# A change to a kernel

A Trainium2 kernel in raw Bass. Each change is traced through the code before it is run; then its result is given, and at the end why.

## The inputs

From the reference program:

~~~python
D_MODEL = 1024
BATCH = 1
SEQ = 256
DEPTH = 2
DEC_BATCH = 1
DEC_SEQ = 64
PAST_LEN = 512
CHUNK = 64
N_MLSTM_LAYERS = (DEPTH + 1) // 2
N_POOL_LAYERS = DEPTH // 2
MLSTM_HEADS = 4
MLSTM_HEAD_DIM = D_MODEL // MLSTM_HEADS
POOL_WINDOWS = (2, 4, 8, 16)
POOL_GROUP = D_MODEL // len(POOL_WINDOWS)
POOL_STATE = max(POOL_WINDOWS) - 1
N_MEM = 256
XATTN_HEADS = 4
XATTN_HEAD_DIM = D_MODEL // XATTN_HEADS
PEER_HEADS = 8
PEER_N_KEYS = 128
PEER_EXPERTS = PEER_N_KEYS * PEER_N_KEYS
PEER_QUERY_DIM = 256
PEER_HALF = PEER_QUERY_DIM // 2
PEER_TOPK = 16
PEER_BLOCK = 256
EPS = 1e-6
kernel_name = "streaming_mlstm_pool_peer_step"
F32 = jnp.float32
_drawn_inputs = setup_inputs
def setup_inputs(seed: int = 0) -> dict:
    key = jax.random.key(seed)
    ks = iter(jax.random.split(key, 40))
    D, H, dh = D_MODEL, MLSTM_HEADS, MLSTM_HEAD_DIM
    def nrm(shape, scale=1.0):
        return jax.random.normal(next(ks), shape, F32) * scale
    def gain(shape):
        return 1.0 + 0.02 * jax.random.normal(next(ks), shape, F32)
    return {
        "x_prompt": nrm((BATCH, SEQ, D)),
        "x_sample": nrm((DEC_BATCH, DEC_SEQ, D)),
        "state_mlstm_C": nrm((N_MLSTM_LAYERS, DEC_BATCH, H, dh, dh), 0.1),
        "state_mlstm_n": nrm((N_MLSTM_LAYERS, DEC_BATCH, H, dh), 0.1),
        "state_mlstm_m": nrm((N_MLSTM_LAYERS, DEC_BATCH, H)),
        "state_pool": nrm((N_POOL_LAYERS, DEC_BATCH, POOL_STATE, D)),
        "cache_mem_k": nrm((DEPTH, DEC_BATCH, N_MEM, XATTN_HEADS, XATTN_HEAD_DIM)),
        "cache_mem_v": nrm((DEPTH, DEC_BATCH, N_MEM, XATTN_HEADS, XATTN_HEAD_DIM)),
        "mem_prompt": nrm((BATCH, N_MEM, D)),
        "g_mix": gain((DEPTH, D)),
        "w_mlstm_in": nrm((N_MLSTM_LAYERS, D, 4 * D + 2 * H), D ** -0.5),
        "b_mlstm_i": nrm((N_MLSTM_LAYERS, H), 0.1),
        "b_mlstm_f": jnp.linspace(3.0, 6.0, H, dtype=F32)[None, :] + nrm((N_MLSTM_LAYERS, H), 0.1),
        "g_mlstm_head": gain((N_MLSTM_LAYERS, D)),
        "w_mlstm_out": nrm((N_MLSTM_LAYERS, D, D), D ** -0.5),
        "w_pool": nrm((N_POOL_LAYERS, len(POOL_WINDOWS), POOL_GROUP, POOL_GROUP), POOL_GROUP ** -0.5),
        "s_pool": gain((N_POOL_LAYERS, D)),
        "g_xattn": gain((DEPTH, D)),
        "g_mem": gain((DEPTH, D)),
        "w_xq": nrm((DEPTH, D, D), D ** -0.5),
        "w_xk": nrm((DEPTH, D, D), D ** -0.5),
        "w_xv": nrm((DEPTH, D, D), D ** -0.5),
        "w_xo": nrm((DEPTH, D, D), D ** -0.5),
        "g_ffn": gain((DEPTH, D)),
        "w_peer_q": nrm((DEPTH, D, PEER_HEADS * PEER_QUERY_DIM), D ** -0.5),
        "peer_keys": nrm((DEPTH, PEER_HEADS, 2, PEER_N_KEYS, PEER_HALF), PEER_HALF ** -0.5),
        "peer_u": nrm((DEPTH, PEER_EXPERTS, D), D ** -0.5),
        "peer_v": nrm((DEPTH, PEER_EXPERTS, D), PEER_HEADS ** -0.5),
        "g_final": gain((D,)),
    }
def setup_inputs(seed=0):
    import zlib
    import numpy as np
    out = dict(_drawn_inputs(seed))
    spreads = {}
    factors = {'s_pool': 2.821, 'g_xattn': 3.929, 'g_mem': 2.836, 'g_final': 2.733}
    for name, (base, spread) in spreads.items():
        noise = np.random.default_rng([zlib.crc32(name.encode()), seed]).standard_normal(out[name].shape)
        drawn = base * np.exp(spread * noise) if base else spread * noise
        out[name] = __import__('jax').numpy.asarray(drawn.astype(out[name].dtype))
    for name, factor in factors.items():
        out[name] = (out[name] * factor).astype(out[name].dtype)
    return out
~~~

## The kernel

This version passes the check below. Parts that the changes do not touch are left out, as marked.

~~~python
from contextlib import ExitStack
import numpy as np
import concourse.bass as bass
import concourse.mybir as mybir
F32, F32R, BF16, F16, U32 = mybir.dt.float32, mybir.dt.float32r, mybir.dt.bfloat16, mybir.dt.float16, mybir.dt.uint32
ALU, ACT, AX = mybir.AluOpType, mybir.ActivationFunctionType, mybir.AxisListType
P = 128
D = 1024
KD = D // P
TOK = 320
TILES = ((0, 128), (128, 128), (256, 64))
NP_ = 256
NS = 64
H = 4
DH = D // H
# ... lines 16 to 19 left out
NK = 128
TOPK = 16
NB = NK
AHEAD = 40
TURN_AT = 31
EXP_AT = 28
GB = 16
EARLY = AHEAD + GB
LATE = NB - EARLY
ROUNDS = LATE // 8
CATCH = EARLY // 8
# ... lines 31 to 34 left out
SLOTS = 8
SLOT_USES = [len(range(s, PICKS, SLOTS)) for s in range(SLOTS)]
STAGE_USES = [len(range(s, NGC, 3)) for s in range(3)]
GATE_UP = 32768.0
EPS = 1e-6
# ... lines 40 to 45 stand in the diff
    ("states", 8, 0), ("out", 6, 0),
    ("memT0", 4, 0), ("memk0", 4, 0), ("memv0", 4, 0), ("memkT0", 4, 0),
# ... lines 48 to 54 stand in the diff
    ("fold1", 2, 0),
]
DJ, AJ = {}, {}
_d = _a = 0
for _n, _dj, _aj in STAGES:
    DJ[_n], AJ[_n] = _d, _a
# ... lines 61 to 69 left out
FIRST_STEP, LAST_STEP = 12, 116
def steps_at(b):
    at = [min(PICKS, max(0, -(-PICKS * (n - FIRST_STEP) // (LAST_STEP - FIRST_STEP)))) for n in range(b, b + 2)]
    return range(*at)
GB_UBANKS = (2, 3)
DBANKS = (2, 3, 4, 5)
# ... lines 76 to 97 left out
    before = flat[flat.index((name, local)) - 1][0]
# ... lines 99 to 130 left out
def bands():
# ... lines 132 to 145 left out
        self.eng, self.sem, self.n, self.i, self.per, self.base = eng, sem, 0, None, 0, 0
# ... lines 147 to 170 left out
def build(nc, t_in, t_out):
    with ExitStack() as ctx:
        def sb(name, cols, dt=F32):
            return ctx.enter_context(nc.sbuf_tensor(name, [P, cols], dt))
        def sem(name):
            return ctx.enter_context(nc.semaphore(name))
# ... lines 177 to 188 left out
        small = sb("small", 64)
        arena = sb("arena", 23552)
        psum = ctx.enter_context(nc.psum_tensor("psum", [P, 8, 512], F32))
        def view(t, off, *dims):
            n = int(np.prod(dims))
            a = t[:, off:off + n]
            if len(dims) == 2:
                return a.rearrange("p (a b) -> p a b", b=dims[1])
            if len(dims) == 3:
                return a.rearrange("p (a b c) -> p a b c", b=dims[1], c=dims[2])
            if len(dims) == 4:
                return a.rearrange("p (a b c d) -> p a b c d", b=dims[1], c=dims[2], d=dims[3])
            return a
# ... lines 202 to 209 left out
        gain = view(gains, 0, 2, D)
# ... lines 211 to 216 left out
        eps_c, one_c = small[:, 15:16], small[:, 16:17]
# ... lines 218 to 241 left out
        R4 = view(arena, 13968, 6, TOK)
        wg = view(arena, 19112, KD, 2 * H)
# ... lines 244 to 253 left out
        mkT, mv_ = view(arena, 2560, KD, MEM), view(arena, 4608, 2, D)
        mk = view(arena, 6656, 2, D)
        skT, sv_ = view(arena, 8704, KD, MEM), view(arena, 10752, 2, D)
        probs = view(arena, 12800, H * 3, MEM)
        probsT = view(arena, 15872, 2, 2, TOK)
        memxs = [view(arena, at, 2, D) for at in (2560, 17152)]
# ... lines 260 to 266 stand in the diff
        cur, cur_s = view(arena, top0, 2, 2, NK), view(arena, top0 + 512, 2, NK)
        spare = view(arena, top0 + 768, 5, 2 * NK)
        v16, i16 = view(arena, top0 + 2048, 10, TOPK), view(arena, top0 + 2208, 10, TOPK).bitcast(U32)
        eq = arena[:, top0:top0 + 1024].bitcast(BF16).rearrange("p (q h k c) -> p q h k c", q=2, k=TOPK, c=TOPK)
        cand = view(arena, top0 + 2368, 5, TOPK * TOPK)
# ... lines 272 to 283 left out
        halves = arena[:, EARLY * NP_:EARLY * NP_ + 3 * 2 * 8 * P // 2].bitcast(F16).rearrange("p (b a t n) -> p b a t n", b=2, a=3, t=8)
# ... lines 285 to 296 left out
        x_loaded = [sem(f"x_loaded{t}") for t in range(3)]
        ident_loaded, tables_loaded, mix_loaded = sem("ident_loaded"), sem("tables_loaded"), sem("mix_loaded")
        w_loaded = [sem(f"w_loaded{s}") for s in range(2)]
        first_gain_loaded = sem("first_gain_loaded")
        gain_loaded = [sem(f"gain_loaded{s}") for s in range(2)]
        mem_loaded, cache_loaded, pool_loaded, prefix_loaded, keys_loaded = (
            sem(n) for n in ("mem_loaded", "cache_loaded", "pool_loaded", "prefix_loaded", "keys_loaded"))
        v_loaded = [sem(f"v_loaded{s}") for s in range(4)]
        g_loaded = [sem(f"g_loaded{s}") for s in range(3)]
        p_loaded = [sem(f"p_loaded{s}") for s in range(2)]
        g_stored = [sem(f"g_stored{s}") for s in range(3)]
        state_stored, mem_stored, pool_stored, y_stored = (
            sem(n) for n in ("state_stored", "mem_stored", "pool_stored", "y_stored"))
        d_filled, d_emptied, a_filled, a_emptied = (sem(n) for n in ("d_filled", "d_emptied", "a_filled", "a_emptied"))
        dve_step, dve_row_step, act_step = sem("dve_step"), sem("dve_row_step"), sem("act_step")
        init_done, std_ready, u_ready, mstd_ready, mu_ready = (
            sem(n) for n in ("init_done", "std_ready", "u_ready", "mstd_ready", "mu_ready"))
        gate_abs, gate_ln, gate_rows, m_ready, w_ready, mexp_ready = (
            sem(n) for n in ("gate_abs", "gate_ln", "gate_rows", "m_ready", "w_ready", "mexp_ready"))
        ws_arg, ws_ready, var_ready, sdev_ready, y_ready = (
            sem(n) for n in ("ws_arg", "ws_ready", "var_ready", "sdev_ready", "y_ready"))
        mx_ready, p_ready, pooled = (sem(n) for n in ("mx_ready", "p_ready", "pooled"))
        top_ready, exp_ready, picked_ready, oh_ready = (
            sem(n) for n in ("top_ready", "exp_ready", "picked_ready", "oh_ready"))
        w_hi_ready, w_lo_ready, quarter_used = (sem(n) for n in ("w_hi_ready", "w_lo_ready", "quarter_used"))
        vhi_ready, v_split, p_split, v_summed, acc_emptied, acc_copied = (
            sem(n) for n in ("vhi_ready", "v_split", "p_split", "v_summed", "acc_emptied", "acc_copied"))
        late_made, early_made, p_hi_ready, weighed_stored = (
            sem(n) for n in ("late_made", "early_made", "p_hi_ready", "weighed_stored"))
        acts_stored, idx_ready, rows_used = (sem(n) for n in ("acts_stored", "idx_ready", "rows_used"))
        acts_gathered = [sem(f"acts_gathered{g}") for g in range(4)]
        rows_gathered = [sem(f"rows_gathered{s}") for s in range(SLOTS)]
        turned_hi = sem("turned_hi")
        half_summed = sem("half_summed")
# ... lines 331 to 336 stand in the diff
        filled_sem = {"d": d_filled, "a": a_filled}
        def split_row(q, part):
            return w_pair[:, q // 2, part, (q % 2) * 2 * P:(q % 2 + 1) * 2 * P]
        def split_pair(q, part):
# ... lines 341 to 346 left out
        def p_block(b):
            return p_early[:, b, :] if b < EARLY else p_late[:, (b - EARLY) // 8 % 2, b % 8, :]
        def turned(stage, tiles):
            for k, (off, rows, q) in enumerate((off, rows, q) for off, rows in tiles for q in range(2)):
                n = DJ[stage] + k
                bank = psum[:, DBANKS[n % 4], :].rearrange("p (b c) -> p b c", c=P)[:, :, 0:rows]
# ... lines 353 to 356 left out
        def lower_group(eng, name, local, i):
            for q in range(4):
                raw, dst = chunk_quarter(name, local, i, q, 1)
                eng.wait_ge(w_hi_ready, i * 4 + (SPLIT[name, local][0] + q + 1))
                eng.tensor_tensor(dst, raw, chunk_quarter(name, local, i, q, 0)[1].bitcast(F32), ALU.subtract
                                  ).then_inc(w_lo_ready, 1)
        def quarter(block, m, q):
            return block[:, 2 * q:2 * q + 2, m * P:(m + 1) * P] if block.shape[-1] == 512 else block[:, m, 2 * q:2 * q + 2, :]
        def x_ready(norm, t):
# ... lines 366 to 372 stand in the diff
            return (acc_emptied, 4 * l + 2 * t + 2) if t < 2 else (d_emptied, DJ[f"fold{l}"] + 2)
        @block.sync
        def _(sp):
            for k, (off, rows) in enumerate(TILES):
                src = t_in["x_prompt"][0, off:off + rows] if k < 2 else t_in["x_sample"][0]
                sp.dma_start(x[0:rows, k, :], src).then_inc(x_loaded[k], 16)
                if k == 0:
                    sp.dma_start(gain[:, 0], t_in["gains"][0].partition_broadcast(P)).then_inc(first_gain_loaded, 16)
            flat = [(n, k) for n, cnt in WEIGHTS for k in range(cnt)]
            def chunk(stage, local, src):
                c = WC[stage] + local
                if c >= 2:
                    name, k = flat[c - 2]
                    sp.wait_ge(w_lo_ready, SPLIT[name, 0][0] + (16 * (k + 1) if name[0] != "U" else 8 * (k + 1)))
                    if name[0] == "U":
                        sp.wait_ge(v_split, NB * (int(name[1]) + 1))
                        sp.wait_ge(rows_used, PICKS * (int(name[1]) + 1))
                if c == 1:
                    sp.wait_ge(w_loaded[0], 16)
                sp.dma_start(W[c % 2], src).then_inc(w_loaded[c % 2], 16)
            def stage(name, src):
                for k in range(src.shape[0]):
                    chunk(name, k, src[k])
            stage("qk", t_in["w_qk"])
            stage("vo", t_in["w_vo"])
            stage("out", t_in["w_out"])
# ... lines 399 to 411 stand in the diff
                sp.dma_start(skT, t_in["cache_kT"][l].rearrange("(b p) m -> p b m", p=P)).then_inc(cache_loaded, 16)
                sp.dma_start(sv_, t_in["cache_v"][l].rearrange("(b p) d -> p b d", p=P)).then_inc(cache_loaded, 16)
                chunk(f"memk{l}", 1, t_in["w_xk"][l][1])
                stage(f"memv{l}", t_in["w_xv"][l])
                stage(f"xq{l}", t_in["w_xq"][l])
                stage(f"xo{l}", t_in["w_xo"][l])
                stage(f"pq{l}", t_in["w_pq"][l])
                U, V = t_in["peer_u"][l], t_in["peer_v"][l]
                for k in range(2):
                    sp.wait_ge(w_lo_ready, split_base(l, 4 * (3 + k)))
                    sp.dma_start(Ublk[k], U[k]).then_inc(w_loaded[k], 16)
                ubase = split_base(l, HP)
                with sp.Fori(0, (EARLY - 4) // 4) as i:
                    for s in range(2):
                        sp.wait_ge(w_lo_ready, i * 16 + (ubase + 8 * (s + 1)))
                        sp.dma_start(Ublk[s], U[i * 2 + (2 + s)]).then_inc(w_loaded[s], 16)
                def u_load(c):
                    sp.wait_ge(w_lo_ready, ubase + 8 * (c - 1))
                    sp.dma_start(Ublk[c % 2], U[c]).then_inc(w_loaded[c % 2], 16)
                def g_load(buffer, g):
                    sp.dma_start(g_ring[buffer], g_dram[l][:, :, g].rearrange("c j x -> j c x")).then_inc(g_loaded[buffer], 16)
# ... lines 433 to 439 left out
                for b in range(3):
                    sp.wait_ge(g_stored[b], 16 * STAGE_USES[b] * (l + 1))
                def v_load(b):
                    if b >= 4:
                        sp.wait_ge(v_split, NB * l + b - 3)
                    sp.dma_start(v_raw[b % 4], V[b // 2][:, b % 2]).then_inc(v_loaded[b % 4], 16)
# ... lines 446 to 454 left out
                for j in range(ROUNDS):
                    for q in range(4):
                        c = first + 2 + 4 * j + q
                        if first + 4 <= c < NB // 2:
                            u_load(c)
                        if q == 0 and 1 <= j < ROUNDS - 1:
                            sp.wait_ge(late_made, LATE * l + 8 * j)
                            g_load((j + 1) % 2, CATCH + j + 1)
                        if q == 2 and j + 1 < CATCH:
                            sp.wait_ge(early_made, EARLY * l + 8 * (j + 1))
# ... lines 465 to 470 stand in the diff
                            sp.wait_ge(late_made, LATE * (l + 1))
                            sp.wait_ge(weighed_stored, 16 * (LATE // 4) * (l + 1))
                        p_load((b - EARLY + 24) // 10)
                    if b >= EARLY + 12 and (b - EARLY) % 8 == 4 and k < ROUNDS:
                        sp.wait_ge(p_split, NB * l + EARLY + 8 * (k - 1))
                        p_load(k)
        @block.gpsimd
        def _(pool):
            pool.dma_start(ident, t_in["constants"][:, 0:P]).then_inc(ident_loaded, 16)
# ... lines 480 to 486 stand in the diff
            def lower_chunk(name, local, first=0):
                with pool.Fori(first, 4) as i:
                    lower_group(pool, name, local, i)
            lower_chunk("qk", 0)
            pool.dma_start(wg, t_in["w_gates"]).then_inc(mix_loaded, 16)
            pool.dma_start(b4[0:4, :], t_in["b_gates"]).then_inc(mix_loaded, 16)
            pool.wait_ge(init_done, 1)
            pool.dma_start(cst[:, P:], t_in["constants"][:, P:]).then_inc(tables_loaded, 16)
            pool.dma_start(m0c[:, 2, :], t_in["state_m"].partition_broadcast(P)).then_inc(mix_loaded, 16)
            lower_chunk("qk", 1)
            pool.dma_start(C_aug, t_in["state_Cn"].rearrange("(b p) e -> p b e", p=P)).then_inc(mix_loaded, 16)
# ... lines 498 to 510 left out
            for l in range(2):
                if l == 0:
                    gain_load(4)
                else:
                    pool.wait_ge(u_ready, 12)
                    pool.dma_start(t_out["pool_p"], u[P - POOLST:P, 1, :]).then_inc(pool_stored, 16)
                    pool.dma_start(t_out["pool_s"], u[NS - POOLST:NS, 2, :]).then_inc(pool_stored, 16)
# ... lines 518 to 527 left out
                pool.wait_ge(d_filled, DJ[f"sc{l}"] + 12)
                pool.dma_start(keysT, t_in["peer_keys"][l]).then_inc(keys_loaded, 16)
# ... lines 530 to 587 left out
            for place, t in enumerate(ORDER["final"]):
                off, rows = TILES[t]
                pool.wait_ge(u_ready, 18 + place + 1)
                dst = t_out["y_p"][off:off + rows] if t < 2 else t_out["y_s"]
# ... lines 592 to 597 left out
        def _(pe):
            def d_bank(n, i=None, per=0):
                if i is None:
                    if n >= 4:
                        pe.wait_ge(d_emptied, n - 3)
                else:
                    assert per % 4 == 0 and n >= 4
                    pe.wait_ge(d_emptied, i * per + (n - 3))
                return psum[:, DBANKS[n % 4], :]
# ... lines 607 to 626 left out
            def split_block(i, per, base, bank, filled=a_filled, quarters=range(4)):
                for q in quarters:
                    pe.wait_ge(w_lo_ready, at(i, 4 * per, base + q + 1))
                    for kk in range(2):
                        k = 2 * q + kk
                        hi, lo = split_pair(q, 0)[:, kk, :], split_pair(q, 1)[:, kk, :]
# ... lines 633 to 636 left out
            def feature_major(name, n_chunks):
                def pair(i):
# ... lines 639 to 645 left out
            def token_major(stage, name, local, tiles, bank_of=d_bank, filled=d_filled, jobs=DJ, base=0, folded=True):
                banks = [None] * len(tiles)
                for k in range(KD):
# ... lines 649 to 661 left out
                    for t, (off, rows) in enumerate(tiles):
                        hi = s_both[:, k, 0:NS] if rows == NS and folded else uT_hi[:, k, off:off + rows]
                        last = pe.matmul(banks[t][0:rows, :], hi, w_lo, start=False, stop=k == KD - 1,
                                         skip_group_check=True)
# ... lines 666 to 771 left out
            def memory(l):
# ... lines 773 to 780 left out
                for j in range(4):
# ... lines 782 to 786 left out
                    last.then_inc(d_filled, 1)
            def attend(l, norm):
# ... lines 789 to 792 left out
                for h in range(H):
                    pe.wait_ge(d_emptied, DJ[f"xq{l}"] + 2 * h + 2)
                    for t, (off, rows) in enumerate(TILES):
# ... lines 796 to 800 left out
                        last.then_inc(d_filled, 1)
                for n, h, k in av_order(l):
                    bank = d_bank(n)
                    if k < 2:
                        pe.wait_ge(p_ready, 12 * l + 3 * h + 3)
                        for t, (off, rows) in enumerate(TILES):
                            last = pe.transpose(bank[:, off:off + rows], probs[0:rows, 3 * h + t, k * P:(k + 1) * P],
                                                ident[0:rows, 0:rows])
                    else:
                        pe.wait_ge(d_emptied, av_pt_done(l, h))
                        c0 = (2 * h + k - 2) * P
                        for vv, a, z in ((mv_, 0, NP_), (sv_, NP_, TOK)):
                            for m in range(2):
                                last = pe.matmul(bank[:, a:z], vv[:, m, c0:c0 + P], probsT[:, h % 2, m, a:z],
                                                 start=m == 0, stop=m == 1)
                    last.then_inc(d_filled, 1)
# ... lines 817 to 822 stand in the diff
                ph, vh = phl[r % 3], vhl[r % 3]
                for t in range(2):
                    hi, lo = ph[:, t * P:(t + 1) * P], ph[:, NP_ + t * P:NP_ + (t + 1) * P]
                    for lhs, part in ((hi, 0), (hi, 1), (lo, 0)):
                        for n in range(2):
                            last = pe.matmul(psum[:, 2 + 2 * t + n, :], lhs, vh[:, part, n * 512:(n + 1) * 512],
# ... lines 829 to 834 stand in the diff
                pe.wait_ge(d_emptied, DJ[f"fn{l}"] + 6)
                pe.wait_ge(keys_loaded, 16 * (l + 1))
                for i in range(2):
                    for kind, m in PQ_ORDER:
                        if kind == "q":
                            split_block(i, 8, split_base(l, m), a_bank(AJ[f"pq{l}"] + m, i, 8))
                        else:
                            pe.wait_ge(a_emptied, i * 8 + (AJ[f"pq{l}"] + m + 1))
                            bank = d_bank(DJ[f"pq{l}"] + m, i, 8)
                            for t, (off, rows) in enumerate(TILES):
# ... lines 845 to 847 left out
                            last.then_inc(d_filled, 1)
# ... lines 849 to 854 left out
                for t, (off, rows) in enumerate(TILES[:2]):
# ... lines 856 to 859 left out
                    last.then_inc(d_filled, 1)
# ... lines 861 to 881 left out
                for n in range(4):
                    last = pe.matmul(psum[:, 2 + n, :], phl[0][:, 0:P], vhl[0][:, 0, 0:512], start=True, stop=False,
                                     skip_group_check=True)
                last.then_inc(v_summed, 2)
                with pe.Fori(0, LATE // 4) as i:
                    for r in range(4):
                        split_block(i, 4, split_base(l, HP + EARLY + r), a_bank(AJ[f"ur{l}"] + r, i, 4))
# ... lines 889 to 892 left out
                for n in range(2):
                    pe.wait_ge(acc_copied, 2 * l + n + 1)
                    pe.matmul(psum[0:NS, n, :], fold, acc_tmp[:, n, :], start=True, stop=True).then_inc(d_filled, 1)
                for b in range(120, NB):
                    v_block(l, b // 6, b % 6, b == NB - 1)
# ... lines 898 to 920 stand in the diff
        @block.scalar
        def _(act):
            step = Chain(act, act_step)
            def row_stats(norm, t):
                rows = TILES[t][1]
                sm, v = x_ready(norm, t)
                act.wait_ge(sm, v)
                step(act.activation(u[0:rows, t, :], x[0:rows, t, :], ACT.Square, accum_out=ss[0:rows, t:t + 1]))
                act.activation(std[0:rows, t:t + 1], ss[0:rows, t:t + 1], ACT.Sqrt, bias=eps_c[0:rows, :], scale=1.0 / D
                               ).then_inc(std_ready, 1)
            def norm_stats(norm):
                act.activation(small[:, 54:55], one_c, ACT.Sqrt)
                for t in ORDER[norm]:
                    row_stats(norm, t)
            def copy_transposes(stage, tiles):
                for n, before, bank, hi, lo in turned(stage, tiles):
                    act.wait_ge(d_filled, n + 1)
                    act.activation(hi, bank, ACT.Copy).then_inc(turned_hi, 1)
            def mem_stats(l):
# ... lines 940 to 949 stand in the diff
            def upper_chunk(name, local, part, behind=None):
                base, used, prev = SPLIT[name, local]
                after_rows = prev is not None and follows_rows(name, local)
                def group(i):
                    for q in range(4):
# ... lines 955 to 967 left out
                        raw, dst = chunk_quarter(name, local, i, q, 0)
                        act.activation(dst, raw, ACT.Copy).then_inc(w_hi_ready, 1)
# ... lines 970 to 1067 left out
            def peer(l):
# ... lines 1069 to 1156 left out
                def p_high(b):
                    if b < EARLY:
                        act.wait_ge(early_made, EARLY * l + b + 1)
# ... lines 1160 to 1162 left out
                    act.wait_ge(v_summed, (NB + 2) * l + max(b, 2))
                    act.activation(phl[b % 3][:, 0:NP_], p_block(b), ACT.Copy).then_inc(p_hi_ready, 1)
                def vhi(b):
                    act.wait_ge(v_loaded[b % 4], 16 * (NB // 4 * l + b // 4 + 1))
                    act.wait_ge(v_summed, (NB + 2) * l + max(b, 2))
                    act.activation(vhl[b % 3][:, 0, :], v_raw[b % 4], ACT.Copy).then_inc(vhi_ready, 1)
                def late_round(i, last=False):
                    for r in range(8):
# ... lines 1171 to 1179 left out
                        if r % 4 == 0:
                            act.wait_ge(acts_stored, i * 32 + 16 * (first_group + EARLY // 4 + group - 1))
                            if not (isinstance(i, int) and i == 0):
                                act.wait_ge(weighed_stored, i * 32 + 16 * (LATE // 4 * l + group - 1))
                        act.activation(s_act[:, buffer, r % 4, :], psum[:, ABANKS[n % 4], 0:TOK], ACT.Gelu).then_inc(a_emptied, 1)
                        if isinstance(i, int) and i == 0 and r == 0:
                            store_samples(EARLY // 4 - 1, 1, AJ[f"gb{l}"] + 5 * (GB - 1) + U_JOB + 1)
# ... lines 1187 to 1193 left out
                for b in range(1, NB):
                    p_high(b)
                    if b + 1 < NB:
                        vhi(b + 1)
            mem_stats(0)
            upper_chunk("out", 0, 1)
# ... lines 1200 to 1206 stand in the diff
                norm_stats(f"fn{l}")
                peer(l)
            norm_stats("final")
        @block.vector
        def _(dve):
            step = Chain(dve, dve_step)
            row_step = Chain(dve, dve_row_step)
            def full(n, i=None, per=0):
                dve.wait_ge(d_filled, n + 1 if i is None else i * per + (n + 1))
                return psum[:, DBANKS[n % 4], :]
            def scale_rows(norm, index, gidx, places=(0, 1, 2)):
                if gidx == 0:
                    dve.wait_ge(first_gain_loaded, 16)
                else:
                    dve.wait_ge(gain_loaded[gidx % 2], 16 * ((gidx + 1) // 2))
                for place in places:
                    t = ORDER[norm][place]
# ... lines 1224 to 1226 left out
                    dve.scalar_tensor_tensor(out=u[0:rows, t, :], in0=x[0:rows, t, :], scalar=rstd[0:rows, t:t + 1],
                                             in1=gain[0:rows, gidx % 2, :], op0=ALU.mult, op1=ALU.mult).then_inc(u_ready, 1)
            def empty_transposes(stage, tiles):
                for n, before, bank, hi, lo in turned(stage, tiles):
                    dve.wait_ge(turned_hi, before + 1)
                    dve.tensor_tensor(lo, bank, hi.bitcast(F32), ALU.subtract).then_inc(d_emptied, 1)
            def add_to_x(stage, halves=(0, 1)):
                for c in halves:
                    for t, (off, rows) in enumerate(TILES):
                        dst = x[0:rows, t, c * 512:(c + 1) * 512]
                        bank = full(DJ[stage] + 3 * c + t)
                        ins = dve.tensor_tensor(dst, bank[0:rows, :], dst, ALU.add)
                        if t == 2:
                            step(ins)
                            ins = dve.tensor_tensor(dst, bank[NS:2 * NS, :], dst, ALU.add)
                        ins.then_inc(d_emptied, 1)
# ... lines 1243 to 1274 left out
            for c in range(2):
                for t, (off, rows) in enumerate(TILES):
                    bank = full(DJ["v"] + 3 * c + t)
                    dst = v_aug[0:rows, t, 2 * c:2 * c + 2, 0:DH]
                    ins = dve.tensor_copy(dst, bank[0:rows, :].rearrange("p (h e) -> p h e", e=DH))
                    if t == 2:
                        step(ins)
                        ins = dve.tensor_tensor(dst, bank[NS:2 * NS, :].rearrange("p (h e) -> p h e", e=DH), dst, ALU.add)
# ... lines 1283 to 1297 left out
            for h in range(H):
                for t, (off, rows) in enumerate(TILES):
                    a, z = ((0, 128), (128, 384), (384, 448))[t]
                    ins = dve.tensor_reduce(rmax[0:rows, t, h:h + 1], wts[0:rows, h, a:z], AX.X, ALU.max)
# ... lines 1302 to 1308 left out
            def gate_gain(c, t):
                rows = TILES[t][1]
                dst = u[0:rows, t, c * 512:(c + 1) * 512]
# ... lines 1312 to 1332 left out
            for t, (off, rows) in enumerate(TILES):
                for q in range(2):
                    bank = full(n)
                    for hh in range(2):
                        h = 2 * q + hh
                        ins = dve.tensor_scalar(kw[0:rows, t, h * DH:(h + 1) * DH], bank[0:rows, hh * DH:(hh + 1) * DH],
# ... lines 1339 to 1346 left out
            for hh in range(H + 1):
# ... lines 1348 to 1352 left out
                if hh >= 1:
                    h = hh - 1
                    for t in range(2):
                        dve.tensor_copy(hn[:, t, h, :], full(n)[:, 0:VA]).then_inc(d_emptied, 1)
# ... lines 1357 to 1361 left out
                    dve.tensor_tensor(hn[0:NS, 2, h, :], full(n)[0:NS, 0:VA], qc_tmp[0:NS, h % 2, :], ALU.add).then_inc(d_emptied, 1)
# ... lines 1363 to 1371 left out
            step(dve.scalar_tensor_tensor(out=rinv, in0=hn[:, :, :, DH], scalar=-1.0, in1=hn[:, :, :, DH], op0=ALU.mult, op1=ALU.max))
            step(dve.tensor_tensor(rinv, rinv, emneg, ALU.max))
            step(dve.reciprocal(rinv, rinv))
            for t, (off, rows) in enumerate(TILES):
                for h in range(H):
                    ins = dve.bn_aggr(mv[0:rows, t, h, :], bnst[0:rows, 4 * t + h, :])
            step(ins)
            step(dve.tensor_tensor(sdev, mv[:, :, :, 1], rinv, ALU.mult))
            dve.tensor_tensor(sdev, sdev, rinv, ALU.mult).then_inc(var_ready, 1)
            dve.wait_ge(sdev_ready, 1)
            step(dve.reciprocal(srec, sdev))
            step(dve.tensor_tensor(srec, srec, rinv, ALU.mult))
            dve.scalar_tensor_tensor(out=nmean, in0=mv[:, :, :, 0], scalar=-1.0, in1=srec, op0=ALU.mult, op1=ALU.mult
                                     ).then_inc(norm_ready, 1)
            for t, (off, rows) in enumerate(TILES):
                for h in range(H):
                    y = hn[0:rows, t, h, 0:DH]
# ... lines 1389 to 1397 stand in the diff
                                             op0=ALU.mult, op1=ALU.mult).then_inc(mu_ready, 1)
            empty_transposes("yT", TILES)
            for b in range(KD):
                dve.scalar_tensor_tensor(out=C_aug[:, b, :], in0=C_aug[:, b, :], scalar=gstate[:, b // 2:b // 2 + 1],
                                         in1=full(DJ["states"] + b)[:, 0:VA], op0=ALU.mult, op1=ALU.add
                                         ).then_inc(d_emptied, 1)
            memory_rows(0)
            add_to_x("out")
            def memory(l):
# ... lines 1407 to 1409 left out
                for k, (name, c, dst) in enumerate(order):
                    if k < 3:
# ... lines 1412 to 1414 left out
                        for t in range(2):
                            dve.tensor_copy(dst[:, t, c * 512:(c + 1) * 512], full(DJ[name] + 2 * c + t)).then_inc(d_emptied, 1)
# ... lines 1417 to 1424 left out
            def attend(l, norm):
                empty_transposes(f"xn{l}", TILES)
                for m in range(8):
                    dve.tensor_copy(qT[:, m, :], full(DJ[f"xq{l}"] + m)[:, 0:TOK]).then_inc(d_emptied, 1)
# ... lines 1429 to 1434 left out
                for j in range(3 * H):
# ... lines 1436 to 1438 left out
                    dve.tensor_scalar(nmx[0:rows, j:j + 1], nmx[0:rows, j:j + 1], -DH ** -0.5, None, ALU.mult).then_inc(mx_ready, 1)
# ... lines 1440 to 1472 left out
            def choose(l):
# ... lines 1474 to 1518 left out
                for t in range(2):
                    dve.tensor_scalar(bits[:, t, 0].rearrange("p (h k) -> p h k", k=TOPK), pos_by_head[:, :, t, :], 4, None,
                                      ALU.logical_shift_right)
                    ins = dve.tensor_scalar(bits[:, t, 1].rearrange("p (h k) -> p h k", k=TOPK), pos_by_head[:, :, t, :], 15, None,
# ... lines 1523 to 1565 left out
            def peer(l, norm):
# ... lines 1567 to 1601 left out
                with dve.Fori(0, GB // 4) as i:
                    step.loop(i, 16)
                    for c in range(8):
# ... lines 1605 to 1614 left out
                        dve.tensor_tensor(spread(oh[:, half, 1]), spread(oh[:, half, 1]),
                                          gate_pairs[:, 1, tok, :].unsqueeze(2).to_broadcast(every), ALU.mult).then_inc(oh_ready, 1)
# ... lines 1617 to 1622 left out
                def p_low(b):
                    ph = phl[b % 3]
                    dve.wait_ge(p_hi_ready, NB * l + b + 1)
                    dve.tensor_tensor(ph[:, NP_:2 * NP_], p_block(b), ph[:, 0:NP_].bitcast(F32), ALU.subtract).then_inc(p_split, 1)
                def v_low(b):
                    dve.wait_ge(vhi_ready, NB * l + b + 1)
# ... lines 1629 to 1645 left out
                for b in range(1, NB):
                    p_low(b)
                    if b + 1 < NB:
                        v_low(b + 1)
                    for k in steps_at(b):
                        gather_step(l, k)
                    if b == LAST_STEP:
# ... lines 1653 to 1665 stand in the diff
                        dve.wait_ge(half_summed, l + 1)
                    else:
                        dve.wait_ge(v_summed, (NB + 2) * (l + 1))
                    for n in range(2):
                        dst = x[:, t, n * 512:(n + 1) * 512]
                        dve.scalar_tensor_tensor(out=dst, in0=psum[:, 2 + 2 * t + n, :], scalar=1.0 / GATE_UP, in1=dst,
                                                 op0=ALU.mult, op1=ALU.add).then_inc(acc_emptied, 1)
            memory(0)
# ... lines 1674 to 1694 stand in the diff
            scale_rows("final", 6, 10, (1, 2))
def av_order(l):
    n = DJ[f"av{l}"]
    for h in range(H + 1):
        for k in ((0, 1) if h < H else ()):
# ... lines 1700 to 1707 left out
OUTPUTS = {"y_p": (NP_, D), "y_s": (NS, D), "Cn_p": (D, VA), "m_p": (1, H), "pool_p": (POOLST, D),
           "mem_k": (2, MEM, D), "mem_v": (2, MEM, D), "Cn_s": (D, VA), "m_s": (1, H), "pool_s": (POOLST, D)}
def chunks(w):
    return np.ascontiguousarray(w.reshape(KD, P, -1, 512).transpose(2, 1, 0, 3))
# ... lines 1712 to 1742 left out
def kernel(**inputs):
# ... lines 1744 to 1747 left out
    t_in = {k: nc.dram_tensor(k, v.shape, F32, kind="ExternalInput").ap() for k, v in arrays.items()}
    t_out = {k: nc.dram_tensor(k, shape, F32, kind="ExternalOutput").ap() for k, shape in OUTPUTS.items()}
# ... lines 1750 to 1752 left out
~~~

## The check

Each version is built for the chip and then run in the instruction-level simulator with its race detector on. The run must end, and the outputs must be finite and agree with the reference within bounds. A version can fail by a data race, a semaphore race, a deadlock, NaN or inf, wrong values, a read of memory that it has not written, or a refusal by the build. The simulator fills memory that was never written with NaN and refuses most reads of bytes that still belong to an earlier tile.

## Change 1, to the kernel above

~~~diff
--- before.py
+++ after.py
@@ -40,6 +40,7 @@
 NEG = -1e30
 POOLW = (2, 4, 8, 16)
 POOLST = 15
+REACH = 16
 STAGES = [
     ("mixn0", 6, 0), ("qk", 16, 0), ("gates", 2, 0), ("v", 6, 0), ("cols", 1, 0), ("rb", 4, 0),
     ("o", 0, 6), ("sel", 1, 0), ("qkt", 12, 0), ("ktok", 6, 0), ("mix", 20, 0), ("statep", 8, 0), ("yT", 6, 0),
@@ -48,7 +49,7 @@
     ("xn0", 6, 0), ("xq0", 8, 0), ("sc0", 12, 0), ("av0", 16, 0), ("xo0", 6, 0),
     ("fn0", 6, 0), ("pq0", HP, HP), ("up0", 0, AHEAD), ("slot0", 2, 0), ("gb0", 0, 5 * GB), ("ur0", 0, LATE),
     ("fold0", 2, 0),
-    ("pool", 20, 0),
+    ("pool", 8, 0),
     ("memT1", 4, 0), ("memk1", 4, 0), ("memv1", 4, 0), ("memkT1", 4, 0),
     ("xn1", 6, 0), ("xq1", 8, 0), ("sc1", 12, 0), ("av1", 16, 0), ("xo1", 6, 0),
     ("fn1", 6, 0), ("pq1", HP, HP), ("up1", 0, AHEAD), ("slot1", 2, 0), ("gb1", 0, 5 * GB), ("ur1", 0, LATE),
@@ -260,7 +261,7 @@
         wpool = view(arena, 0, 4, 2, DH)
         bandp, bands_ = view(arena, 2048, 4, 2, NP_), view(arena, 4096, 4, NS)
         plT = view(arena, 4352, KD, TOK)
-        pool_tmp = view(arena, 8192, 2, DH)
+        pool_tmp = view(arena, 6912, 2, 512)
         pqT = view(arena, 0, KD, TOK)
         keysT = view(arena, 2560, HP, NK)
         top0 = AHEAD * NP_
@@ -331,6 +332,8 @@
         samples_paired = sem("samples_paired")
         norm_ready, z_ready = sem("norm_ready"), sem("z_ready")
         prefix_clear, zero_ready, u32_ready = sem("prefix_clear"), sem("zero_ready"), sem("u32_ready")
+        sample_band_filled, sample_band_copied, sample_pool_filled = (
+            sem(n) for n in ("sample_band_filled", "sample_band_copied", "sample_pool_filled"))
         block = ctx.enter_context(nc.Block())
         def at(i, per, n):
             return n if i is None else i * per + n
@@ -366,7 +369,7 @@
             if norm == "mix0":
                 return x_loaded[t], 16
             if norm in ("xn0", "xn1"):
-                return (d_emptied, DJ["out"] + 4 + t) if norm == "xn0" else (pooled, 9 + t + 1)
+                return (d_emptied, DJ["out"] + 4 + t) if norm == "xn0" else (pooled, (4, 6, 2)[t])
             if norm in ("fn0", "fn1"):
                 return d_emptied, DJ["xo" + norm[2]] + 4 + t
             l = 0 if norm == "mix1" else 1
@@ -399,13 +402,7 @@
             for l in range(2):
                 if l == 0:
                     sp.wait_ge(d_emptied, DJ["mix"] + 20)
-                else:
-                    sp.wait_ge(p_split, NB)
-                    sp.dma_start(wpool, t_in["w_pool"]).then_inc(pool_loaded, 16)
-                    sp.dma_start(arena[:, 2048:4352], t_in["bands"]).then_inc(pool_loaded, 16)
-                    sp.wait_ge(prefix_clear, 1)
-                    sp.dma_start(u[NS:NS + POOLST, 2, :], t_in["state_pool"]).then_inc(prefix_loaded, 16)
-                sp.dma_start(memxs[l], t_in["mem_prompt"].rearrange("(b p) d -> p b d", p=P)).then_inc(mem_loaded, 16)
+                    sp.dma_start(memxs[0], t_in["mem_prompt"].rearrange("(b p) d -> p b d", p=P)).then_inc(mem_loaded, 16)
                 chunk(f"memk{l}", 0, t_in["w_xk"][l][0])
                 if l == 0:
                     sp.wait_ge(state_stored, 64)
@@ -465,6 +462,17 @@
                             g_load(2, j + 1)
                 for b in range(4, NB):
                     v_load(b)
+                    if l == 0 and b == 116:
+                        sp.wait_ge(p_split, 17)
+                        sp.dma_start(arena[:, 2048:4352], t_in["bands"]).then_inc(pool_loaded, 16)
+                    if l == 0 and b == 118:
+                        sp.dma_start(wpool, t_in["w_pool"]).then_inc(pool_loaded, 16)
+                    if l == 0 and b == 122:
+                        sp.wait_ge(prefix_clear, 1)
+                        sp.dma_start(u[NS:NS + POOLST, 2, :], t_in["state_pool"]).then_inc(prefix_loaded, 16)
+                    if l == 0 and b == 124:
+                        sp.wait_ge(p_split, EARLY + 64)
+                        sp.dma_start(memxs[1], t_in["mem_prompt"].rearrange("(b p) d -> p b d", p=P)).then_inc(mem_loaded, 16)
                     k = (b - EARLY - 4) // 8 + 1
                     if b in (EARLY - 24, EARLY - 14):
                         if b == EARLY - 24:
@@ -480,7 +488,7 @@
             def gain_load(k):
                 if k >= 2:
                     sm, v = {"mix0": (u_ready, 3), "head": (y_ready, 12), "mem0": (mu_ready, 2), "xn0": (u_ready, 6),
-                             "fn0": (u_ready, 9), "mix1": (u_ready, 12), "spool": (pooled, 12),
+                             "fn0": (u_ready, 9), "mix1": (u_ready, 12), "spool": (pooled, 6),
                              "mem1": (mu_ready, 4), "xn1": (u_ready, 15)}[GAINS[k - 2]]
                     pool.wait_ge(sm, v)
                 pool.dma_start(gain[:, k % 2], t_in["gains"][k].partition_broadcast(P)).then_inc(gain_loaded[k % 2], 16)
@@ -817,6 +825,15 @@
                 pe.wait_ge(d_emptied, DJ[f"av{l}"] + 16)
                 for c in range(2):
                     token_major(f"xo{l}", f"xo{l}", c, TILES, base=3 * c)
+            def sample_bands():
+                pe.wait_ge(pool_loaded, 32)
+                pe.wait_ge(prefix_loaded, 16)
+                pe.wait_ge(u_ready, 10)
+                pe.wait_ge(acc_copied, 2)
+                for b in range(KD):
+                    last = pe.matmul(psum[:, 6, b * NS:(b + 1) * NS], u[:, 2, b * P:(b + 1) * P], bands_[:, b // 2, :],
+                                     start=True, stop=True)
+                last.then_inc(sample_band_filled, 1)
             def v_block(l, i, r, last_block=False):
                 pe.wait_ge(p_split, i * 6 + (NB * l + r + 1))
                 pe.wait_ge(v_split, i * 6 + (NB * l + r + 1))
@@ -829,6 +846,8 @@
                                              start=False, stop=False, skip_group_check=True)
                     if last_block and t == 0:
                         last.then_inc(half_summed, 1)
+                        if l == 0:
+                            sample_bands()
                 last.then_inc(v_summed, 1)
             def peer(l, norm):
                 u_transposes(f"fn{l}", norm)
@@ -898,23 +917,34 @@
             memory(0)
             attend(0, 1)
             peer(0, 2)
-            pe.wait_ge(pool_loaded, 32)
-            pe.wait_ge(prefix_loaded, 16)
-            pe.wait_ge(u_ready, 12)
-            for b in range(KD):
-                bank = d_bank(DJ["pool"] + b)
-                for s in range(2):
-                    pe.matmul(bank[:, 0:NP_], u[:, s, b * P:(b + 1) * P], bandp[:, b // 2, s, :], start=s == 0, stop=s == 1)
-                pe.matmul(bank[:, NP_:TOK], u[:, 2, b * P:(b + 1) * P], bands_[:, b // 2, :], start=True, stop=True
-                          ).then_inc(d_filled, 1)
-            for g in range(4):
-                pe.wait_ge(d_emptied, DJ["pool"] + 2 * g + 2)
-                for t, (off, rows) in enumerate(TILES):
-                    bank = d_bank(DJ["pool"] + KD + 3 * g + t)
+            def pool_groups(bank, t, pair):
+                off, rows = TILES[t]
+                for g in (2 * pair, 2 * pair + 1):
                     for c in range(2):
-                        last = pe.matmul(bank[0:rows, 0:DH], plT[:, 2 * g + c, off:off + rows], wpool[:, g, c, :],
-                                         start=c == 0, stop=c == 1)
+                        last = pe.matmul(bank[0:rows, g % 2 * DH:(g % 2 + 1) * DH], plT[:, 2 * g + c, off:off + rows],
+                                         wpool[:, g, c, :], start=c == 0, stop=c == 1)
+                return last
+            pe.wait_ge(sample_band_copied, 1)
+            pe.wait_ge(d_emptied, DJ["fold0"] + 2)
+            for pair in range(2):
+                pool_groups(psum[:, pair, :], 2, pair).then_inc(sample_pool_filled, 1)
+            pe.wait_ge(acc_emptied, 4)
+            for t in range(2):
+                pe.wait_ge(u_ready, 11 + t)
+                for q in range(2):
+                    bank = d_bank(DJ["pool"] + 2 * t + q)
+                    for b in range(4 * q, 4 * q + 4):
+                        lo = b % 4 * P
+                        last = pe.matmul(bank[:, lo:lo + P], u[:, t, b * P:(b + 1) * P], bandp[:, b // 2, t, t * P:(t + 1) * P],
+                                         start=True, stop=t == 0, skip_group_check=True)
+                        if t == 1:
+                            last = pe.matmul(bank[:, lo:lo + REACH], u[:, 0, b * P:(b + 1) * P], bandp[:, b // 2, 0, P:P + REACH],
+                                             start=False, stop=True, skip_group_check=True)
                     last.then_inc(d_filled, 1)
+            for t in range(2):
+                pe.wait_ge(d_emptied, DJ["pool"] + 2 * t + 2)
+                for pair in range(2):
+                    pool_groups(d_bank(DJ["pool"] + 4 + 2 * t + pair), t, pair).then_inc(d_filled, 1)
             memory(1)
             attend(1, 4)
             peer(1, 5)
@@ -940,10 +970,11 @@
                 if l == 0:
                     act.wait_ge(y_ready, 12)
                 else:
-                    act.wait_ge(d_filled, DJ["pool"] + 8)
-                    act.wait_ge(pool_stored, 32)
+                    act.wait_ge(d_filled, DJ["pool"] + 4)
                 act.wait_ge(mem_loaded, 16 * (l + 1))
                 for t in range(2):
+                    if l and t:
+                        act.wait_ge(pool_stored, 32)
                     step(act.activation(u[:, t, :], memxs[l][:, t, :], ACT.Square, accum_out=mss[:, t:t + 1]))
                     act.activation(mstd[:, t:t + 1], mss[:, t:t + 1], ACT.Sqrt, bias=eps_c, scale=1.0 / D
                                    ).then_inc(mstd_ready, 1)
@@ -1200,7 +1231,18 @@
             upper("out", 1)
             for l in range(2):
                 if l:
-                    norm_stats("mix1")
+                    act.activation(small[:, 54:55], one_c, ACT.Sqrt)
+                    row_stats("mix1", 2)
+                    act.wait_ge(sample_band_filled, 1)
+                    act.activation(plT[:, :, NP_:TOK], psum[:, 6, :].rearrange("p (b c) -> p b c", c=NS), ACT.Copy
+                                   ).then_inc(sample_band_copied, 1)
+                    row_stats("mix1", 0)
+                    row_stats("mix1", 1)
+                    for k in range(4):
+                        n, t, q = DJ["pool"] + k, k // 2, k % 2
+                        act.wait_ge(d_filled, n + 1)
+                        act.activation(plT[:, 4 * q:4 * q + 4, t * P:(t + 1) * P],
+                                       psum[:, DBANKS[n % 4], :].rearrange("p (b c) -> p b c", c=P), ACT.Copy).then_inc(d_emptied, 1)
                     mem_stats(1)
                 memory(l)
                 attend(l)
@@ -1389,9 +1431,11 @@
                     dve.wait_ge(z_ready, 4 * t + h + 1)
                     dve.tensor_tensor(y, y, u[0:rows, t, h * DH:(h + 1) * DH], ALU.mult).then_inc(y_ready, 1)
             def memory_rows(l):
-                gidx = 2 if l == 0 else 7
-                dve.wait_ge(gain_loaded[gidx % 2], 16 * ((gidx + 1) // 2))
                 for t in range(2):
+                    memory_row(l, t)
+            def memory_row(l, t):
+                    gidx = 2 if l == 0 else 7
+                    dve.wait_ge(gain_loaded[gidx % 2], 16 * ((gidx + 1) // 2))
                     dve.wait_ge(mstd_ready, 2 * l + t + 1)
                     step(dve.reciprocal(mrstd[:, t:t + 1], mstd[:, t:t + 1]))
                     dve.scalar_tensor_tensor(out=u[:, t, :], in0=memxs[l][:, t, :], scalar=mrstd[:, t:t + 1], in1=gain[:, gidx % 2, :],
@@ -1653,13 +1697,13 @@
                         dve.wait_ge(rows_used, PICKS * (l + 1))
                         for n in range(2):
                             dve.tensor_copy(acc_tmp[:, n, :], psum[:, 6 + n, :]).then_inc(acc_copied, 1)
+                    if l == 0 and b == LAST_STEP + 2:
+                        dve.memset(u[NS:P, 2, :], 0.0).then_inc(prefix_clear, 1)
                     if b == 125:
                         for n in range(2):
                             dst = x[0:NS, 2, n * 512:(n + 1) * 512]
                             full(DJ[f"fold{l}"] + n)
                             dve.tensor_tensor(dst, psum[0:NS, n, :], dst, ALU.add).then_inc(d_emptied, 1)
-                if l == 0:
-                    dve.memset(u[NS:P, 2, :], 0.0).then_inc(prefix_clear, 1)
                 scale_rows(*(("mix1", 3, 5) if l == 0 else ("final", 6, 10)), (0,))
                 for t in range(2):
                     if t == 0:
@@ -1674,21 +1718,34 @@
             attend(0, 1)
             peer(0, 2)
             scale_rows("mix1", 3, 5, (1, 2))
-            for b in range(KD):
-                dve.tensor_copy(plT[:, b, :], full(DJ["pool"] + b)[:, 0:TOK]).then_inc(d_emptied, 1)
+            def add_pooled(k, t, pair):
+                rows = TILES[t][1]
+                if t == 2:
+                    dve.wait_ge(sample_pool_filled, pair + 1)
+                    bank = psum[:, pair, :]
+                else:
+                    n = DJ["pool"] + 4 + 2 * t + pair
+                    dve.wait_ge(d_emptied, DJ["pool"] + 4)
+                    bank = full(n)
+                if k >= 2:
+                    dve.wait_ge(pooled, k - 1)
+                tmp, dst = pool_tmp[0:rows, k % 2, :], x[0:rows, t, pair * 512:(pair + 1) * 512]
+                ins = dve.tensor_tensor(tmp, bank[0:rows, :], gain[0:rows, 0, pair * 512:(pair + 1) * 512], ALU.mult)
+                if t == 2:
+                    step(ins)
+                else:
+                    ins.then_inc(d_emptied, 1)
+                    dve.wait_ge(d_emptied, n + 1)
+                dve.tensor_tensor(dst, dst, tmp, ALU.add).then_inc(pooled, 1)
             dve.wait_ge(gain_loaded[0], 16 * 3)
-            for g in range(4):
-                if g == 3:
-                    memory_rows(1)
-                for t, (off, rows) in enumerate(TILES):
-                    n = DJ["pool"] + KD + 3 * g + t
-                    if 3 * g + t >= 2:
-                        dve.wait_ge(pooled, 3 * g + t - 1)
-                    tmp, dst = pool_tmp[0:rows, (3 * g + t) % 2, :], x[0:rows, t, g * DH:(g + 1) * DH]
-                    dve.tensor_tensor(tmp, full(n)[0:rows, 0:DH], gain[0:rows, 0, g * DH:(g + 1) * DH], ALU.mult
-                                      ).then_inc(d_emptied, 1)
-                    dve.wait_ge(d_emptied, n + 1)
-                    dve.tensor_tensor(dst, dst, tmp, ALU.add).then_inc(pooled, 1)
+            add_pooled(0, 2, 0)
+            add_pooled(1, 2, 1)
+            add_pooled(2, 0, 0)
+            memory_row(1, 0)
+            add_pooled(3, 0, 1)
+            memory_row(1, 1)
+            add_pooled(4, 1, 0)
+            add_pooled(5, 1, 1)
             memory(1)
             attend(1, 4)
             peer(1, 5)
~~~

### Trace

1. Hunks in order.
- Constants: `REACH = 16`. `("pool", 8, 0)` replaces 20, so every later DJ falls by 12.
- Views: `pool_tmp` moves to arena 6912..7936, shape 2x512.
- Semaphores: three new ones, `sample_band_filled`, `sample_band_copied`, `sample_pool_filled`.
- `x_ready`: xn1 waits `pooled` at (4, 6, 2)[t].
- sync: the bands, wpool, prefix and `memxs[1]` loads move into the layer 0 V loop at b = 116, 118, 122, 124; the `p_split` NB wait goes.
- gpsimd: the spool gain wait becomes `pooled` 6.
- PE: `sample_bands` (bank 6) inside the last v_block; the pool stage is rebuilt on banks 0, 1 and DBANKS.
- scalar: `mem_stats` waits change; it now fills plT.
- vector: `memory_row`, an earlier memset of `u[NS:P, 2]`, and `add_pooled`.

2. Stage count. 20-8 = 12 is a multiple of 4, so `DBANKS[n % 4]` keeps its phase for all later stages and their loops. New jobs: 4 band jobs (t, q) plus 4 group jobs (t, pair) = 8. The sample jobs use their own semaphores. The count agrees.

3. Is arena 2048..4352 free when the bands load? P blocks are 256 columns, so this range is blocks 8..16. `sp.wait_ge(p_split, 17)` means `p_low` has finished blocks 0..16, and each `p_low` waits for `p_high`. wpool at 0..2048 is blocks 0..7, covered by the same wait earlier in the same program. The two loads add 32, and `sample_bands` waits for 32. Both are complete at that value.

4. Does the prefix load follow the memset? DVE clears `u[NS:P, 2]` at b = 118 and increments `prefix_clear`; sync waits for 1, then writes rows 64..78. Sync reaches this after `v_load(122)`, which waits `v_split` 119, reached by `v_low(118)` during DVE's b = 117. DVE's own b = 118 needs V block 119, issued earlier, and P round 7, also issued earlier. No cycle there. Does anything use `u[64:128, 2]` at b = 118? The gather rows are done at LAST_STEP through `rows_used`. `acc_tmp`, read by the fold until b = 125, is declared in a line left out; printed lines show no overlap with u.

5. `memxs[1]`, arena 17152..19200, loads after `p_split` 120. Blocks 112..119 use late buffer (112-56)//8 % 2 = 1; blocks 120..127 use buffer 0. So the load is safe if its range avoids buffer 0. The `p_late` view is left out. The last P load, at b = 116, is k = 8 and targets buffer 0. The printed wait matches buffer 1 being dead.

6. Removing `p_split` NB also exposes skT and sv_, arena 8704..12800, which are early blocks 34..49. The layer 1 chunk before them waits `v_split` NB (when its predecessor is a U chunk), and sync has already waited `p_split` 120. Blocks 34..49 are finished.

7. `sample_bands`. Order on PE: last block t = 0, `half_summed`, then waits `u_ready` 10, `acc_copied` 2 and the loads. `u_ready` 10 comes from DVE `scale_rows(... (0,))`, before its `half_summed` wait; it needs scalar's `row_stats("mix1", 2)`, which waits `d_emptied` fold0+2, reached at b = 125. DVE then adds t = 0 and waits `v_summed`, which PE signals after the sample matmuls. No engine in this circle waits backwards.
Bank 6 was last read by the DVE copy into `acc_tmp`; `acc_copied` 2 orders it. Eight outputs of 64 columns fill 512, each start and stop in one matmul. Clearing bits leaves finished data alone, as the Trainium skill's PSUM page says. Banks 2..5 keep their open sums.

8. Scalar copies bank 6 to plT columns 256..319 after `sample_band_filled`. plT, 4352..6912, is P blocks 17..26; PE's last block had waited `p_split` NB, so all readers are done. The copy increments `sample_band_copied`, which PE awaits before reading plT and long before bank 6 returns to the a jobs.

9. Sample groups: PE waits `d_emptied` fold0+2, so DVE has left banks 0 and 1. Per bank, g even fills 0..255 and g odd fills 256..511, 64 rows. The second start clears bits of a finished group only. DVE reads after `sample_pool_filled` pair+1.

10. Prompt bands: `acc_emptied` 4 frees banks 2..5. With mix1 order 2, 0, 1 (the explicit scalar order), `u_ready` 11 is tile 0 and 12 is tile 1. For t = 0 the matmul uses band source 0, columns 0..127. For t = 1, b = 5, lo = 128: source 1 writes 128 columns with start, setting bits; source 0 then adds to the first 16. Could the start for b = 6 damage b = 5? It clears bits after b = 5 is complete. Longest window 16 reaches 15 tokens back, so outputs 128..142 suffice. A causal tile 0 needs nothing from source 1. Values hold.

11. Job semaphores. Scalar increments `d_emptied` from fold0+2 to pool+4, each after its `d_filled`. k = 0: q = 0 copies plT 0..3; k = 3 copies plT 4..7 of t = 1. PE waits pool+2 for t = 0, pool+4 for t = 1. Could DVE's increments mix with scalar's? `dve.wait_ge(d_emptied, DJ["pool"] + 4)` precedes the first, so the count has one owner at a time. PE job pool+4 waits pool+1, and pool+7 waits pool+4, both met.

12. `add_pooled`: k = 0, 1 are samples; `step(ins)` orders tmp. k = 2 waits `pooled` 1, freeing tmp 0; k = 5 waits 4, freeing tmp 1. x tile 0's read follows PE's `acc_emptied` 4 through `d_filled`. tmp at 6912..7936 overlaps only finished P blocks, and lies inside mk (6656..8704), which is written after these adds. Final pooled: t2 by 2, t0 by 4, t1 by 6, matching `(4, 6, 2)`. Gain slot 0 holds spool (48) and is replaced at `pooled` 6.

13. `mem_stats(1)`: tile 0 of u is overwritten after `d_filled` pool+4, when all band matmuls are done; tile 1 additionally waits `pool_stored` 32. Only tiles 1 and 2 are stored. `memory_row(1, 0)` waits `mstd_ready` 3, which depends on nothing later on DVE; gain 7 comes after `u_ready` 12, already reached. No deadlock. The xn1 square of tile 0 needs `pooled` 4, which follows `memory_row(1, 0)`; PE's reads of it are ordered by scalar's left-out memory code.

14. Operands: scalar and DVE read PSUM, one PSUM input each, fp32; the memset starts at partition 64. All legal.

15. No fault was met in the printed lines. The riskiest new accesses are the memset at b = 118 and the `memxs[1]` load; the latter is closed by `sp.wait_ge(p_split, EARLY + 64)` given buffer parity, while the former rests on a left-out `acc_tmp` declaration. The forecast is a pass, with a data race as the remaining risk.

Verdict before the run: it passes the check (chance of passing: 77 in 100).

### Result

The version passed the check.

## Why change 1 passed

A near version failed with a semaphore race:

~~~text
SemaphoreRace: DVE (I-19353) increments semaphore 133:d_emptied from 196 to 197 and is not ordered after PE (I-7716)'s wait for it >= 196, which can be met by Activation (I-13770) (incremented it to 195), Activation (I-13772) (incremented it to 196) and also by Activation (I-13770) (incremented it to 195) and this update: on hardware the wait may pass after either.
~~~

From that version to this one:

~~~diff
--- before.py
+++ after.py
@@ -1726,4 +1726,5 @@
                 else:
                     n = DJ["pool"] + 4 + 2 * t + pair
+                    dve.wait_ge(d_emptied, DJ["pool"] + 4)
                     bank = full(n)
                 if k >= 2:
~~~

The easiest place to break is `d_emptied` in the new pool stage, which two engines increment. With DJ["pool"] = 192, which agrees with the message's 195, 196 and 197, Activation's four plT copies raise it from 192 to 196. DVE's prompt `add_pooled` calls then raise it from 196.

PE starts the tile 0 groups at 194, so `full(n)` can let DVE go on while Activation's copies k = 2 and k = 3 are still pending. PE needs 196 before the tile 1 groups, at `pe.wait_ge(d_emptied, DJ["pool"] + 2 * t + 2)`; `d_bank` for the last job also waits for 196. The message does not say which of these it names. If a DVE increment could stand in for a copy, 196 would not prove that both tile 1 parts of plT were written.

The near version lacks only `dve.wait_ge(d_emptied, DJ["pool"] + 4)`. Its message names that mix: Activation's updates to 195 and 196, and DVE's update. With the line, DVE adds only after Activation alone has reached 196.

The rule, from the message, is that a wait must not be satisfiable by alternative unordered increments. Stale plT values on hardware were not run.

The trace in hindsight. The trace found no fault.

Step 11 decided it. It asked whether DVE's increments could mix with scalar's and closed that with the exact line the near version lacks.

Step 15 ranked the memset and the `memxs[1]` load as riskiest, though the near failure was in the count of step 11.

Step 4 rested on the left-out `acc_tmp` declaration, step 5 on the left-out `p_late` view, and step 8's return of bank 6 to the a jobs on the left-out `ABANKS`. The pass settles these for the simulator only.

To carry over. When a change lets a second engine increment a counting semaphore, check at each wait that every increment it does not count is ordered after the wait or after the increments it counts. Filled-side waits do not prove finished the earlier copies that PE had not waited for before it filled.
